# A change to a kernel

A Trainium2 kernel in Tile. Each change is traced through the code before it is run; then its result is given, and at the end why.

## The inputs

From the reference program:

~~~python
D_MODEL = 1024
BATCH = 1
SEQ = 512
DEPTH = 2
N_MIXERS = 3
POOL_WINDOWS = (2, 4, 8, 16)
POOL_GROUPS = len(POOL_WINDOWS)
POOL_GROUP_DIM = D_MODEL // POOL_GROUPS
SGU_CHUNK = 128
SGU_WIDTH = D_MODEL
SGU_HEAD_DIM = 128
SGU_HEADS = SGU_WIDTH // SGU_HEAD_DIM
MLA_HEADS = 16
MLA_Q_LORA = 256
MLA_KV_LORA = 128
MLA_NOPE = 128
MLA_ROPE = 64
MLA_V = 128
ROPE_THETA = 10000.0
Q_BLOCK = 128
D_FF = 4 * D_MODEL
RMS_EPS = 1e-6
LN_EPS = 1e-5
MAX_POS_OFFSET = 4096
N_POOL_LAYERS = len(range(0, DEPTH, N_MIXERS))
N_SGU_LAYERS = len(range(1, DEPTH, N_MIXERS))
N_MLA_LAYERS = len(range(2, DEPTH, N_MIXERS))
kernel_name = 'hybrid_pool_sgu_mla_decoder'
~~~

The reference program's inputs, by name, type and shape:

~~~text
x: float32 [1, 512, 1024]
c: float32 [1, 1024]
positions: int32 [1, 512]
ada_w: float32 [2, 1024, 6144]
ada_b: float32 [2, 6144]
norm_mix_g: float32 [2, 1024]
norm_mlp_g: float32 [2, 1024]
pool_w: float32 [1, 4, 256, 256]
pool_scale: float32 [1, 1024]
sgu_w_in: float32 [1, 1024, 2048]
sgu_ln_g: float32 [1, 1024]
sgu_ln_b: float32 [1, 1024]
sgu_w_s: float32 [1, 8, 128, 128]
sgu_b_s: float32 [1, 8, 128]
sgu_w_out: float32 [1, 1024, 1024]
mla_w_dq_dkv: float32 [0, 1024, 448]
mla_q_norm_g: float32 [0, 256]
mla_kv_norm_g: float32 [0, 128]
mla_w_uq: float32 [0, 256, 3072]
mla_w_ukv: float32 [0, 128, 4096]
mla_w_o: float32 [0, 2048, 1024]
mlp_w1: float32 [2, 1024, 4096]
mlp_w2: float32 [2, 4096, 1024]
final_g: float32 [1024]
~~~

## The kernel

This version passes the check below. Parts that the changes do not touch are left out, as marked.

~~~python
from contextlib import ExitStack
import concourse.bass as bass
import concourse.tile as tile
from concourse import mybir
from concourse._compat import with_exitstack
F32 = mybir.dt.float32
F32R = mybir.dt.float32r
AF = mybir.ActivationFunctionType
ALU = mybir.AluOpType
PSUM = bass.MemoryType.PSUM
PE = mybir.EngineType.PE
P = 128
D = 1024
S = 512
KD = D // P
NT = S // P
HEADS = 8
RMS_EPS = 1e-6
LN_EPS = 1e-5
SWEEP = 7
LATE = 5
LINE = 128
SHIFT = {"o": 64, "q": 0, "g": 0}
BASE = 32
V_C, V_ADAB, V_MIX, V_MLP, V_N = 0, 8, 104, 120, 136
def c_sc(n, k):
    return 24 * n + 2 * k
def c_sh(n, k):
    return 24 * n + 2 * k + 1
def c_g(n, k):
    return 24 * n + 16 + k
LOADS = """
# ... lines 33 to 35 left out
WORK = """
    cab edge sq0 rowc sq2 sq3 sq1V rms m20 m22 rowp m21 m23 gt11 fin2 bandr gm2 win2 we2 gt10 pd2 win1 m12
    pr2 win3 m10 gc1 m11 bc1 ad21 m13 gm0 ad20 sm23 fin1 m33 we1 pd1 win0 m01 sm22 m02 m00 m03 pr1 ad10
    fin0 pd0 m32 gm3 m30 we0 pr0 m31 fin3 sm10 pd3 ad11 we3 sm21 sm11 hi0 pr3 sm20 ad00 sm13 sm12 sm01
    ad01 sm02 sm03 n00 tn2 sm00 tn0 ad30 s3 ad31 n01 sm30 sm31 sm33 sm32 td2 tot td0 tn3 nf0 n21 n11 tn1
    diag td3 td1 lo0
"""
GM = [0, 2, 3]
GT = [1]
BUSY = {"rowc": 10, "gm2": 7, "win2": 3, "gm3": 2, "rb": 2, "sweep": 4}
EARLY = 2
COLUMNS = (0, 1, 2, 3, 5, 9, 12, 14, 17, 21, 25, 29, 34, 38, 42, 46, 57, 58, 58, 59, 59, 60, 60, 61)
A_PARTS = (6, 8, 10, 15)
@with_exitstack
def decoder_kernel(ctx: ExitStack, tc: tile.TileContext, xtok, vecs, rows, fgrow, ada0, adag, ada1, pool_w, w1s, w1, w1f, w1b, w2, w2e, w_v, w_u, w_o, wsT, lnp, bs, out):
    nc = tc.nc
    V, A, G, T = nc.vector, nc.scalar, nc.gpsimd, nc.tensor
    ctx.enter_context(tc.manual_schedule(engines={PE}))
    big = ctx.enter_context(tc.tile_pool(name="big", bufs=1))
    w4 = ctx.enter_context(tc.tile_pool(name="w4", bufs=3))
    wts = ctx.enter_context(tc.tile_pool(name="wts", bufs=5))
    cp = ctx.enter_context(tc.tile_pool(name="cp", bufs=1))
    sm = ctx.enter_context(tc.tile_pool(name="sm", bufs=3))
    ps = ctx.enter_context(tc.tile_pool(name="ps", bufs=4, space=PSUM))
    xz = ctx.enter_context(tc.tile_pool(name="xz", bufs=4, space=PSUM))
    ALL = slice(None)
    tok = [slice(P * t, P * t + P) for t in range(NT)]
    def shift(pool, words):
        if words % LINE:
            pool.tile([P, words % LINE], F32, name="shift", tag=f"shift{len(shifts)}", bufs=1)
            shifts.append(words)
    shifts = []
    def f32(t):
        return t.bitcast(F32)
    def bank(name, pool=None):
        pool = pool or ps
        return pool.tile([P, S], F32, name=name, tag="mm" if pool is ps else "xz")
    vec = cp.tile([P, V_N], F32, name="vec")
    nc.sync.dma_start(vec, vecs)
    ones = cp.tile([P, P], F32, name="ones")
    V.memset(ones, 1.0)
    mhalf = cp.tile([P, 4], F32, name="mhalf")
    G.memset(mhalf, -0.5)
    ident = cp.tile([P, P], F32, name="ident")
    G.memset(ident, 0.0)
    G.affine_select(out=ident, in_=ident, compare_op=ALU.not_equal, fill=1.0, base=0, pattern=[[-1, P]], channel_multiplier=1)
    mods = [cp.tile([P, 48], F32, name=f"mods{i}") for i in range(2)]
    scl = [[cp.tile([P, KD], F32, name=f"scl{i}{n}") for n in range(2)] for i in range(2)]
    GAP = 16
    shift(big, BASE - GAP)
    def hparts(gap):
        t = big.tile([P, 2 * KD * S + GAP], F32R, name="hb", tag="hb")
        return t[:, GAP - gap : GAP - gap + 2 * KD * S].rearrange("p (h k s) -> p h k s", h=2, k=KD)
    h_ = [hparts(GAP)]
    shift(big, LINE - GAP)
    x_ = [big.tile([P, 2, D], F32, name=f"x{h}", tag=f"x{h}") for h in range(2)]
    shift(big, GAP)
    cb = big.tile([P, D], F32, name="cb")
    gb_ = [big.tile([P, D], F32, name="gb", tag="gb")]
    def X(t):
        return x_[t // 2][:, t % 2]
    def H(k, c):
        return h_[0][:, 0, k, c], h_[0][:, 1, k, c]
    shift(sm, 64)
    def mod(i, c):
        return mods[i][:, c : c + 1]
    def raw4(src):
        r = w4.tile([P, D], F32, name="raw", tag="w4")
        nc.sync.dma_start(r, src)
        return r
    def wtile(tag, dt=F32R):
        return wts.tile([P, D], dt, name=tag, tag=tag)
    def wpair():
        return wtile("wh"), wtile("wl")
    latest = [None]
    def split(r, n=1):
        h, l = wpair()
        latest[0] = h
        for q in range(n):
            c = slice(D // n * q, D // n * (q + 1))
            A.activation(h[:, c], r[:, c], AF.Copy)
            V.tensor_tensor(l[:, c], r[:, c], f32(h[:, c]), ALU.subtract)
        return h, l
    def cut(hl_, *ix):
        return hl_[0][ix], hl_[1][ix]
    def mm3(o, w, m, first, last, two=None, **kw):
        (wh, wl), (mh, ml) = w, m
        T.matmul(o, wl, mh, start=first, stop=False, **kw)
        T.matmul(o, wh, ml, start=False, stop=False, **kw)
        for c in (slice(0, two), slice(two, None)) if two else (ALL,):
            T.matmul(o[:, c], wh, mh[:, c], start=False, stop=last and c.stop is None, **kw)
    def finish_mods(i, b, pm):
        V.tensor_tensor(mods[i][:, 2 * b : 2 * b + 2], pm, vec[:, V_ADAB + 48 * i + 2 * b : V_ADAB + 48 * i + 2 * b + 2], ALU.add)
        n, q = divmod(b, 12)
        if q < 8:
            g0 = (V_MIX, V_MLP)[n] + 8 * i + q
            V.scalar_tensor_tensor(scl[i][n][:, q : q + 1], mod(i, 2 * b), 1.0, vec[:, g0 : g0 + 1], ALU.add, ALU.mult)
    pmv = {}
    def ada_load(src, get):
        r = get()
        nc.sync.dma_start(r, src)
        return r
    def ada_tile(i, t, r, late=False):
        b, j = divmod(t, 2)
        if j == 0:
            pmv[i, b] = sm.tile([P, 2], F32, name="pmv", tag="pmv")
        if late:
            A.activation(pmv[i, b][:, j : j + 1], f32(latest[0])[:, 0:1], AF.Copy)
        V.scalar_tensor_tensor(r, r, 1.0, cb, ALU.mult, ALU.mult, accum_out=pmv[i, b][:, j : j + 1])
        if j == 1:
            finish_mods(i, b, pmv.pop((i, b)))
    def get_gb():
        return big.tile([P, D], F32, name="ada", tag="gb")
    def late_gb():
        r = get_gb()
        A.activation(r[:, 0:1], f32(latest[0])[:, 0:1], AF.Copy)
        return r
    def get4():
        return w4.tile([P, D], F32, name="ada", tag="w4")
    h32, xd = [], []
    dram = ctx.enter_context(tc.tile_pool(name="dram", bufs=1, space=bass.MemoryType.DRAM))
    def spill(h, queue=G):
        xd.append(dram.tile([P, 2, D], F32, name=f"xd{h}{len(h32)}"))
        queue.dma_start(xd[h], x_[h])
    def spread_cols(cols, name):
        po = bank("pb")[0:KD, 0:P]
        T.transpose(po, cols, ident)
        r = sm.tile([KD, P], F32, name="line", tag="line", bufs=1)
        A.activation(r, po, AF.Copy)
        line = dram.tile([KD, P], F32, name=name)
        G.dma_start(line, r)
        gb_[0] = big.tile([P, D], F32, name="gb", tag="gb")
        G.dma_start(gb_[0], line.rearrange("(o k) p -> o (k p)", o=1).to_broadcast([P, D]))
    def power(v, n):
        r = sm.tile([P, n], F32, name="rr", tag=f"rr{n}")
        G.tensor_tensor(r, v, mhalf[:, 0:n], ALU.pow)
        return r
    def rsqrt(src, mul, eps, n):
        v = sm.tile([P, n], F32, name="rv", tag=f"rv{n}")
        V.tensor_scalar(v, src, mul, eps, ALU.mult, ALU.add)
        return power(v, n)
    with (
        tc.tile_pool(name="st", bufs=1) as st,
        tc.tile_pool(name="st2", bufs=2) as st2,
        tc.manual_schedule(engines={mybir.EngineType.DVE, mybir.EngineType.Activation, mybir.EngineType.SP}),
    ):
        row = st.tile([P, D], F32, name="row")
        for r in range(3):
            (nc.sync, nc.scalar)[r > 0].dma_start(row[32 * r : 32 * r + 1], rows[r : r + 1])
        W = P + 16
        band = st.tile([P, 2, 4, W], F32, name="band")
# ... lines 187 to 193 left out
        edge = st.tile([P, 16], F32, name="edge")
        for t in range(16):
            V.memset(edge[:, t : t + 1], 1.0 / (t + 1))
        def edges():
            for g in range(4):
                win = 2 << g
                m = band[:, 0, g, : win - 1]
                V.scalar_tensor_tensor(m, edge[:, : win - 1], float(win), m, ALU.mult, ALU.mult)
            m = band.rearrange("p n g w -> p (n g) w")[:, :, 0:P]
            V.tensor_tensor(m, m, ident.unsqueeze(1).to_broadcast([P, 8, P]), ALU.subtract)
        ss = cp.tile([P, NT], F32, name="ss")
        sqs = {e: st.tile([P, D], F32, name=f"sq{j}") for j, e in enumerate((V, A))}
        def squares(out, t, c, on):
            j = sqs[on][:, 0 : c.stop - c.start]
            if on is A:
                A.activation(j, X(t)[:, c], AF.Square, scale=D**-0.5, accum_out=out)
            else:
                V.scalar_tensor_tensor(j, X(t)[:, c], 1.0 / D, X(t)[:, c], ALU.mult, ALU.mult, accum_out=out)
        ca = st.tile([P, KD], F32, name="ca")
        A.activation(ca, vec[:, V_C : V_C + KD], AF.Silu)
        cab = st.tile([P, KD, P], F32, name="cab")
        psb = st.tile([P, D], F32, name="psb")
        def busy(name, o, what=None):
            what = cab.rearrange("p k c -> p (k c)") if what is None else what
            n = min(256, what.shape[-1])
            for _ in range(BUSY.get(name, 0)):
                T.matmul(o[:, 0:n], ones, what[:, 0:n], start=True, stop=True)
        def spread_row(o, r, f):
            for n in range(2):
                pc = bank("pc")
                if (r, n) == (0, 0):
                    busy("rowc", pc, ones)
                T.matmul(pc, ones[32 * r : 32 * r + 1, :], row[32 * r : 32 * r + 1, S * n : S * n + S], start=True, stop=True)
                A.activation(o[:, S * n : S * n + S], pc, f)
        bandr = st.tile([P, NT, 4, W], F32, name="bandr")
        rt = []
        def rms():
            v0 = sm.tile([P, NT], F32, name="rv4", tag="rv4")
            V.tensor_scalar(v0, ss, RMS_EPS, None, ALU.add)
            rt.append(power(v0, NT))
        def bands():
            for t in range(NT):
                A.activation(bandr[:, t], band[:, 1 if t else 0], AF.Copy, scale=rt[0][:, t : t + 1])
        slots = [(w4, "w4")] * 3 + [(wts, "wh"), (wts, "wl")] * 5
        tiles, taken, nslot = {}, {tag: [] for tag in ("w4", "wh", "wl")}, [0]
        queue = LOADS.split()
        pw = st.tile([P, KD, 256], F32, name="pw")
        def places(name):
            kind = name.rstrip("0123456789")
            if kind == "n" and int(name[1]) > 1:
                return slots[0:1]
            return [slots[(nslot[0] + j) % len(slots)] for j in range({"ag": 2, "m": 1, "gt": 1, "n": 1}.get(kind, 0))]
        def load(name):
            kind, d = name.rstrip("0123456789"), [int(c) for c in name if c.isdigit()]
            for j, (pool, tag) in enumerate(places(name)):
                r = pool.tile([P, D], F32, name="ada", tag=tag) if pool is w4 else wtile(tag, F32)
                src = {"ag": lambda g: adag[GM.index(g), j], "m": lambda g, q: ada0[4 * g + q], "gt": lambda g, q: ada0[32 + 2 * GT.index(g) + q], "n": lambda k, q: ada0[16 + 2 * k + q]}[kind]
                nc.sync.dma_start(r, src(*d))
                tiles[name, j] = r, tag, len(taken[tag])
# ... lines 253 to 262 left out
        def loads():
            def free(pool, tag):
                bufs = 3 if pool is w4 else 5
                return len(taken[tag]) < bufs or taken[tag][-bufs]
            while queue and all(free(*at) for at in places(queue[0])):
                load(queue.pop(0))
        def take(name, j=0):
            r, tag, n = tiles.pop((name, j))
            taken[tag][n] = True
            return r
        def column(name, out):
            r = take(name)
            V.scalar_tensor_tensor(r, r, 1.0, cb, ALU.mult, ALU.mult, accum_out=out)
        b0 = st.tile([P, KD], F32, name="b0")
        pm4 = [sm.tile([P, 4], F32, name="pm4", tag=f"pm4{g}", bufs=1) for g in range(4)]
        pmg = [sm.tile([P, 2], F32, name="pmg", tag=f"pmg{g}", bufs=1) for g in range(4)]
        def m(g, j):
            column(f"m{g}{j}", pm4[g][:, j : j + 1])
        def fin(g):
            win = 2 << g
            c, k = slice(4 * g, 4 * g + 4), slice(2 * g, 2 * g + 2)
            V.tensor_tensor(mods[0][:, c], pm4[g], vec[:, V_ADAB + c.start : V_ADAB + c.stop], ALU.add)
            V.scalar_tensor_tensor(scl[0][0][:, k], mods[0][:, c.start : c.stop : 2], 1.0, vec[:, V_MIX + k.start : V_MIX + k.stop], ALU.add, ALU.mult)
            sh = mods[0][:, c.start + 1 : c.stop : 2]
            V.scalar_tensor_tensor(b0[:, k], sh, win * (1.0 / win), sh, ALU.mult, ALU.subtract)
        pgs, dgs = {}, {}
        def gm(g):
            po = pgs[g] = bank("pg", xz)[:, 0:256]
            busy(f"gm{g}", po)
            for j in range(2):
                r = take(f"ag{g}", j).rearrange("p (k c) -> p k c", k=4)
                for k in range(4):
                    T.matmul(po, cab[:, 4 * j + k], r[:, k], start=(j + k == 0), stop=False)
            T.matmul(po, ones[32:33, :], row[32:33, 256 * g : 256 * g + 256], start=False, stop=True)
        def gt(g, j):
            column(f"gt{g}{j}", pmg[g][:, j : j + 1])
        def gc(g):
            pm = pmg[g]
            dg = dgs[g] = st2.tile([P, 2, P], F32, name="dgg", tag="dgg")
            V.tensor_tensor(pm, pm, vec[:, V_ADAB + c_g(0, 2 * g) : V_ADAB + c_g(0, 2 * g) + 2], ALU.add)
            for j in range(2):
                A.activation(dg[:, j], ident, AF.Copy, scale=pm[:, j : j + 1])
        def bc(g):
            pgs[g] = bank("pg", xz)[:, 0:256]
            T.matmul(pgs[g], ones, dgs.pop(g), start=True, stop=True)
        def we(g):
            gp = st2.tile([P, 256], F32, name="gp", tag="gp")
            V.tensor_tensor(gp, pgs.pop(g), psb[:, 256 * g : 256 * g + 256], ALU.mult)
            c = slice(2 * g, 2 * g + 2)
            V.tensor_tensor(pw[:, c], pw[:, c], gp.unsqueeze(1).to_broadcast([P, 2, 256]), ALU.mult)
        pqs, pds, pos = {}, {}, {}
        def windows(g):
            for k in (2 * g, 2 * g + 1):
                po = pqs[k] = bank("pq")
                if k % 2 == 0:
                    busy(f"win{g}", po)
                for t in range(NT):
                    n = P if t == NT - 1 else W
                    T.matmul(po[:, P * t : P * t + n], X(t)[:, P * k : P * k + P], bandr[:, t, g, 0:n], start=(t == 0), stop=(t == NT - 1), skip_group_check=True)
        def pooled(g):
            for k in (2 * g, 2 * g + 1):
                pds[k] = st2.tile([P, S], F32, name="pd", tag=f"pd{k % 2}")
                A.activation(pds[k], pqs.pop(k), AF.Identity, bias=b0[:, k : k + 1], scale=scl[0][0][:, k : k + 1])
        def product(g):
            for h in range(2):
                po = pos[g, h] = bank("po", xz).rearrange("p (t c) -> p t c", t=2)
                for q in range(2):
                    t = 2 * h + q
                    for j in range(2):
                        T.matmul(po[:, q], pds[2 * g + j][:, P * t : P * t + P], pw[:, 2 * g + j], start=(j == 0), stop=(j == 1))
        xf = st.tile([P, KD, S], F32, name="xf")
        ssg = st.tile([P, NT, 4], F32, name="ssg")
        def add(g, h):
            c = slice(256 * g, 256 * g + 256)
            V.tensor_tensor(x_[h][:, :, c], x_[h][:, :, c], pos.pop((g, h)), ALU.add)
        def sums_of(g, t, on=A):
            squares(ssg[:, t, g : g + 1], t, slice(256 * g, 256 * g + 256), on)
        pxs = {}
        def turn(g):
            for k in (2 * g, 2 * g + 1):
                pxs[k] = bank("px")
            for h in range(2):
                for k in (2 * g, 2 * g + 1):
                    for t in (2 * h, 2 * h + 1):
                        T.transpose(pxs[k][:, P * t : P * t + P], X(t)[:, P * k : P * k + P], ident)
        def turned(g):
            for k in (2 * g, 2 * g + 1):
                A.activation(xf[:, k], pxs.pop(k), AF.Copy)
        wk = {}
        pm2 = {}
        def n_(k, j):
            if k not in pm2:
                pm2[k] = sm.tile([P, 2], F32, name="pm2", tag="pmv")
            column(f"n{k}{j}", pm2[k][:, j : j + 1])
        def n_fin(k):
            for q in range(2):
                c, b = c_sc(1, k) + q, V_ADAB + c_sc(1, k) + q
                A.activation(mod(0, c), pm2[k][:, q : q + 1], AF.Identity, bias=vec[:, b : b + 1])
            g = vec[:, V_MLP + k : V_MLP + k + 1]
            A.activation(scl[0][1][:, k : k + 1], mod(0, c_sc(1, k)), AF.Identity, scale=g, bias=g)
        def sweep_load(k):
            r = st2.tile([P, D], F32, name="raw", tag="raw")
            nc.sync.dma_start(r[:, 0 : P * SWEEP], w1s[k])
            wk[k] = [r[:, 0 : P * SWEEP]]
        def sweep_hi(k):
            wk[k] += [t[:, LINE - GAP : LINE - GAP + P * SWEEP] for t in wpair()]
            A.activation(wk[k][1], wk[k][0], AF.Copy)
        def sweep_lo(k):
            V.tensor_tensor(wk[k][2], wk[k][0], f32(wk[k][1]), ALU.subtract)
        s3 = sm.tile([P, NT], F32, name="s3", tag="s3", bufs=1)
        diag = st.tile([P, NT, P], F32, name="diag")
        ht, rbs = {}, []
        def sum3():
            V.tensor_reduce(s3, ssg[:, :, 0:3], mybir.AxisListType.X, ALU.add)
            V.tensor_scalar(s3, s3, RMS_EPS, None, ALU.add)
        def tot():
            V.tensor_tensor(s3, s3, ssg[:, :, 3], ALU.add)
            rt.append(power(s3, NT))
        def spread_norms():
            rbs.append(bank("rb", xz))
            busy("rb", rbs[0])
            for t in range(NT):
                r = rt[1][:, t : t + 1]
                if t % 2:
                    V.tensor_scalar(diag[:, t], ident, r, None, ALU.mult)
                else:
                    A.activation(diag[:, t], ident, AF.Copy, scale=r)
                T.matmul(rbs[0][:, tok[t]], ones, diag[:, t], start=True, stop=True)
        def norm_hi(k):
            t = ht[k] = st2.tile([P, S], F32, name="ht", tag="ht")
            V.scalar_tensor_tensor(t, xf[:, k], scl[0][1][:, k : k + 1], rbs[0], ALU.mult, ALU.mult)
            A.activation(H(k, ALL)[0], t, AF.Identity, bias=mod(0, c_sh(1, k)))
        def norm_lo(k):
            h, l = H(k, ALL)
            V.scalar_tensor_tensor(l, ht.pop(k), mod(0, c_sh(1, k)), f32(h), ALU.add, ALU.subtract)
        work = dict(
            rowc=lambda: spread_row(cb, 0, AF.Silu),
            rowp=lambda: spread_row(psb, 2, AF.Copy),
            cab=lambda: V.tensor_copy(cab, ca.unsqueeze(2).to_broadcast([P, KD, P])),
            sq=lambda t, on=A: squares(ss[:, t : t + 1], t, slice(0, D), on),
            sm=sums_of, rms=rms, edge=edges, bandr=bands, m=m, n=n_, nf=n_fin, fin=fin, gm=gm, gt=gt, gc=gc, bc=bc, we=we,
            win=windows, pd=pooled, pr=product, ad=add, tn=turn, td=turned, s=lambda _: sum3(), tot=tot,
            diag=spread_norms, hi=sweep_hi, lo=sweep_lo,
        )
        loads()
        for op in WORK.split():
# ... lines 409 to 411 left out
            loads()
        sweep = [bank("po", xz) for _ in range(SWEEP - 4)] + [bank("po") for _ in range(4)]
        busy("sweep", sweep[0])
        for k in range(KD):
            norm_hi(k)
            if k + 1 < KD:
                queue += [n for n in (f"n{k + 1}0", f"raw{k + 1}", f"n{k + 1}1") if n not in LOADS]
                loads()
                if f"n{k + 1}0" not in WORK:
                    n_(k + 1, 0)
                norm_lo(k)
                sweep_hi(k + 1)
                if f"n{k + 1}1" not in WORK:
                    n_(k + 1, 1)
                n_fin(k + 1)
                sweep_lo(k + 1)
            else:
                norm_lo(k)
            (xh, xl), (wh, wl) = H(k, ALL), wk[k][1:]
            fs = [slice(P * f, P * f + P) for f in range(SWEEP)]
            for f in range(EARLY):
                T.matmul(sweep[f], wl[:, fs[f]], xh, start=(k == 0), stop=False)
                T.matmul(sweep[f], wh[:, fs[f]], xh, start=False, stop=False)
            for f in range(EARLY):
                T.matmul(sweep[f], wh[:, fs[f]], xl, start=False, stop=(k == KD - 1))
            for f in range(EARLY, SWEEP):
                two = S // 2 if (k, f) == (KD - 1, SWEEP - 1) else None
                mm3(sweep[f], ((wh[:, fs[f]], wl[:, fs[f]])), (xh, xl), k == 0, k == KD - 1, two)
        for h in range(2):
            spill(h, nc.scalar)
    vy = ctx.enter_context(tc.tile_pool(name="vy", bufs=1))
    def ytile(name):
        return vy.tile([P, NT, D], F32, name=name, tag="y")
    ORDER = (1, 5, 6, 3, 7, 2, 4)
    IN_X = (1, 6, 7, 4)
    CHAIN = {5: (0, 1), 6: (1, 1), 4: (1, 0)}
    def parts(o, a):
        A.activation(o[0], a, AF.Copy)
        V.tensor_tensor(o[1], a, f32(o[0]), ALU.subtract)
    FROM = (2, 1)
    def mlp(i, first, extra, last, ending):
        with (
            tc.tile_pool(name="gq", bufs=3) as gq,
            tc.tile_pool(name="su", bufs=1) as su,
            tc.tile_pool(name="pad0", bufs=1) as pad0,
            tc.tile_pool(name="op", bufs=2) as op,
            tc.tile_pool(name="pad1", bufs=1) as pad1,
            tc.tile_pool(name="w2p", bufs=3) as w2p,
            tc.tile_pool(name="hx", bufs=1) as hx,
        ):
# ... lines 462 to 464 left out
            def y(t, dh):
                if not y_:
                    y_.append(ytile("y"))
                return y_[0][:, t, S * dh : S * dh + S]
            def square(t):
                A.activation(t, t, AF.Square)
            def new_g(c, j):
                g[c, j] = gq.tile([P, 4, S], F32, name="g", tag="g")
            def put(f, po):
                c, q = divmod(f, 8)
                j, p = divmod(q, 4)
                if p == 0:
                    new_g(c, j)
                t = g[c, j][:, p]
                A.activation(t, po, AF.Relu)
                square(t)
            def quad(c, r, j):
                return g[c, j].rearrange("p a (h r t) -> p a h r t", h=2, r=2)[:, :, :, r]
            def f_prep(u):
                c, f = u
                return split(raw4(w1[8 * c + f] if i == 0 else w1f[8 * c + f]))
            def f_run(u, w):
                c, f = u
                po = bank("po")
                wv = w[0].rearrange("p (k c) -> p k c", k=KD), w[1].rearrange("p (k c) -> p k c", k=KD)
                n = 256
                for t in range(0, S, n):
                    for k in range(KD):
                        mm3(po[:, t : t + n], cut(wv, ALL, k), H(k, slice(t, t + n)), k == 0, k == KD - 1)
                put(8 * c + f, po)
            sums_a = {}
            def a_parts(step):
                blocks = [[H(slice(4 * j, 4 * j + 4), slice(256 * r, 256 * r + 256)) for j in range(2)] for r in range(2)]
                def operand(pool, tag):
                    o = pool.tile([P, 2, 4, 256], F32R, name="as", tag=tag)
                    return o[:, 0], o[:, 1]
                def difference(p, q):
                    t, u = (r.rearrange("p (k c) -> p k c", k=4) for r in (get_gb(), get4()))
                    for n, o in enumerate((t, u)):
                        V.tensor_tensor(o, f32(p[n]), f32(q[n]), ALU.subtract)
                    V.tensor_tensor(t, t, u, ALU.add)
                    return t
                if step == 0:
                    sums_a.update({1: blocks[0][0], 2: blocks[0][1], 4: blocks[1][1]})
                    shift(hx, LINE - GAP)
                    m, o = 5, operand(hx, "hx")
                    sums_a["t"] = difference(blocks[1][0], blocks[1][1])
                elif step < 3:
                    m, o = (6, operand(big, "x0")) if step == 1 else (3, operand(big, "x1"))
                    for q in range(2):
                        V.tensor_tensor(sums_a["t"], sums_a["t"], f32(blocks[0][step - 1][q]), ALU.subtract if step == 1 else ALU.add)
                else:
                    m, o = 7, blocks[1][0]
                    sums_a["t"] = difference(blocks[0][0], blocks[1][0])
                parts(o, sums_a["t"] if step < 2 else sums_a.pop("t"))
                sums_a[m] = o
            def a_sums(step):
                def a(r, j):
                    return h32[0][:, 4 * j : 4 * j + 4, 256 * r : 256 * r + 256]
                def operand(pool, tag):
                    t = pool.tile([P, 2, 4, 256], F32R, name="as", tag=tag)
                    return t[:, 0], t[:, 1]
                def minus(o, p, q):
                    V.tensor_tensor(o, p, q, ALU.subtract)
                first, half = slice(0, 256), slice(256, 512)
                if step == 0:
                    sums_a.update({1: H(slice(0, 4), first), 2: H(slice(4, 8), first), 4: H(slice(4, 8), half)})
                    shift(hx, LINE - GAP)
                    minus(a(1, 1), a(1, 0), a(1, 1))
                    m, o = 5, operand(hx, "hx")
                elif step == 1:
                    minus(a(1, 1), a(1, 1), a(0, 0))
                    m, o = 6, operand(big, "x0")
                elif step == 2:
                    minus(a(0, 0), a(0, 0), a(1, 0))
                    V.tensor_tensor(a(1, 1), a(1, 1), a(0, 1), ALU.add)
                    m, o = 3, operand(big, "x1")
                else:
                    m, o = 7, H(slice(0, 4), half)
                parts(o, a(0, 0) if m == 7 else a(1, 1))
                sums_a[m] = o
            blks = {}
            def quad_at(c, j):
                return 2 * (c - FROM[i]) + j + i * 2 * (4 - FROM[0])
            def blk(c, j, r, n):
                if (c, j, r, n) not in blks:
                    blks[c, j, r, n] = raw4(w1b[quad_at(c, j), r, n])
                return blks[c, j, r, n]
            def s_prep(u):
                c, j, m = u
                def b(r, n):
                    return blk(c, j, r, n)
                def add(o, r, n):
                    G.dma_start(o, w1b[quad_at(c, j), r, n], accum_op=ALU.add)
# ... lines 559 to 568 left out
                more = {1: (c, j, 0, 1), 5: (c, j, 1, 1), 3: (c, j, 1, 0), 7: (*nxt, 0, 0), 2: (*nxt, 0, 1), 4: (*nxt, 1, 1)}.get(m)
                if more and more[0] < 4:
                    blk(*more)
                return w
            XS, ZS = [], []
            def s_run(u, w):
# ... lines 575 to 581 left out
                po = banks[0].rearrange("p (a t) -> p a t", a=2)
                wv = w[0].rearrange("p (k c) -> p k c", k=4), w[1].rearrange("p (k c) -> p k c", k=4)
                for f in range(2):
                    for k in range(4):
                        mm3(po[:, f], cut(wv, ALL, k, slice(P * f, P * f + P)), cut(sums_a[m], ALL, k), start and f + k == 0, stop and f + k == 4, skip_group_check=True)
                def block(r, n):
                    return g[c, j][:, 2 * n : 2 * n + 2, 256 * r : 256 * r + 256]
# ... lines 589 to 601 left out
            held = {}
            def by_dma(c):
                return (i, c) != (0, 0)
            def b_of(c, r, n, chain=False):
                kw = dict(name="bt", tag="bt", bufs=1) if chain else dict(name="b", tag="b", bufs=2)
                t = w2p.tile([P, 4, S], F32, **kw)
                nc.sync.dma_start(t, w2[i, c, r, n])
                return t
            def b_add(t, c, r, n):
                G.dma_start(t, w2[i, c, r, n], accum_op=ALU.add)
            def p_prep(u):
                c, m = u
                B = held
                def s_tile(name):
                    return su.tile([P, 4, 2, P], F32, name=name, tag=name)
                if m == 1:
                    wb = B["t"] = b_of(c, 0, 0, True)
                    a = quad(c, 0, 0)
                elif m == 5:
                    wb = B["t"]
                    if not by_dma(c):
                        B["b12"] = b_of(c, 0, 1)
                        V.tensor_tensor(wb, wb, B["b12"], ALU.add)
                    a = B["s"] = s_tile("s")
                    V.tensor_tensor(a, quad(c, 1, 0), quad(c, 1, 1), ALU.subtract)
                elif m == 6:
                    wb = B["t"]
                    if not by_dma(c):
                        B["b22"] = b_of(c, 1, 1)
                        V.tensor_tensor(wb, wb, B["b22"], ALU.add)
                    a = B["s"]
                    V.tensor_tensor(a, a, quad(c, 0, 0), ALU.subtract)
                    B["u"] = s_tile("u")
                    V.tensor_tensor(B["u"], quad(c, 0, 0), quad(c, 1, 0), ALU.subtract)
                elif m == 3:
                    if by_dma(c):
                        wb = b_of(c, 1, 1)
                        B["b12"] = b_of(c, 0, 1)
                    else:
                        wb = B.pop("b22")
                    a = B.pop("s")
                    V.tensor_tensor(a, quad(c, 0, 1), a, ALU.add)
                elif m == 7:
                    wb = B.pop("b12")
                    a = B.pop("u")
                elif m == 2:
                    wb = b_of(c, 1, 0)
                    a = quad(c, 0, 1)
                else:
                    wb = B.pop("t")
                    a = quad(c, 1, 1)
                oh = op.tile([P, 4, 2, P], F32R, name="oh", tag="oh")
                ol = op.tile([P, 4, 2, P], F32R, name="ol", tag="ol")
                parts((oh, ol), a)
                w = [split(wb[:, 2 * q : 2 * q + 2].rearrange("p a b -> p (a b)")) for q in range(2)]
                nxt = {1: 5, 5: 6, 6: 4}.get(m)
                if nxt == 4 or nxt and by_dma(c):
                    b_add(wb, c, *CHAIN[nxt])
                if m == 3:
                    b_add(B["b12"], c, 1, 1)
                return (oh, ol), w
            narrow = [False]
            XB, ZB = {}, {}
            TAKES = {1: (0, 0), 5: (1, 1), 6: (0, 1), 3: (0, 1), 7: (1, 1), 2: (0, 0), 4: (1, 0)}
            seen = set()
            def fold(t, dh):
                c = slice(S * dh, S * dh + S)
                V.tensor_tensor(y(t, dh), y(t, dh), gb_[0][:, c], ALU.mult)
                V.tensor_tensor(X(t)[:, c], X(t)[:, c], y(t, dh), ALU.add)
            def p_run(u, ready):
# ... lines 672 to 679 left out
                for p in range(4):
                    wv = cut(w[p // 2], ALL, slice(S * (p % 2), S * (p % 2) + S))
                    for hf in halves:
                        two = S // 2 if narrow[0] and p == 3 and hf else None
                        mm3(banks[hf], cut(o, ALL, p, hf), wv, start and p == 0, stop and p == 3, two, skip_group_check=True)
                minus = m in (6, 7)
                for hf in halves:
# ... lines 687 to 695 left out
            def q_prep(u):
# ... lines 697 to 701 left out
                if t < 2:
                    oh = op.tile([P, KD, P], F32R, name="qh", tag="oh")
                    ol = op.tile([P, KD, P], F32R, name="ql", tag="ol")
                else:
                    o = w2p.tile([P, 2, KD, P], F32R, name="qo", tag="b", bufs=2)
                    oh, ol = o[:, 0], o[:, 1]
                for j in range(2):
                    k = slice(4 * j, 4 * j + 4)
                    parts((oh[:, k], ol[:, k]), g[3, j][:, :, tok[t]])
                kept[t] = oh, ol
                return kept[t]
            kept = {}
            def q_run(u, o):
# ... lines 715 to 719 left out
                for c in range(0, S, n):
                    po = bank("pm", xz)
                    for k in range(KD):
                        w = cut(wq[dh][k // 2], ALL, slice(S * (k % 2) + c, S * (k % 2) + c + n))
                        two = S // 2 if narrow[0] and k == KD - 1 and n == S else None
                        mm3(po[:, 0:n], cut(o, ALL, k), w, k == 0, k == KD - 1, two)
                    last(t, S * dh + c, n, po[:, 0:n], None if end else y(t, dh))
                if dh and t == 2:
                    ending()
            done = first(put)
            units = [("f", (0, f)) for f in range(done, 8)]
            for c in range(3):
                if c + 1 < FROM[i]:
                    fs, lead, step = [("f", (c + 1, f)) for f in range(8)], 3, (1,) * 7
                else:
                    fs, lead, step = [("s", (c + 1, j, m)) for j in range(2) for m in ORDER], 3, (2, 2, 2, 2, 2, 1, 0)
                units += fs[0:lead]
                fs = fs[lead:]
                for m, n in zip(ORDER, step):
                    units.append(("p", (c, m)))
                    units += fs[0:n]
                    fs = fs[n:]
            units += [("q", (dh, t)) for dh in range(2) for t in range(NT)]
            prep = {"f": f_prep, "s": s_prep, "p": p_prep, "q": q_prep}
            run = {"f": f_run, "s": s_run, "p": p_run, "q": q_run}
            def items(kind, u):
                return {"f": 1, "s": 1, "p": 2, "q": 4 if u[1] == 0 else 0}[kind]
            def ahead(n):
                if i == 0 and ("s", (FROM[0], 0, 1)) not in units[: n + 5]:
                    return min(n + 3, len(units))
                m, s = n + 1, items(*units[n])
                while m < len(units) and m < n + 5:
                    s += items(*units[m])
                    if s > 5 and m > n + 1:
                        break
                    m += 1
                return m
            ready = {}
            extra, at = list(extra), 0
            for n, (kind, u) in enumerate(units):
                for m in range(n, ahead(n)):
                    if m not in ready:
                        ready[m] = prep[units[m][0]](units[m][1])
                while at < len(extra) and extra[at][0] <= n:
                    extra[at][1]()
                    at += 1
                if i == 0 and n in A_PARTS:
                    a_parts(A_PARTS.index(n))
                narrow[:] = [units[n + 1 : n + 2] and (units[n + 1][0] in "sf" or i and units[n + 1] == ("q", (1, NT - 1)))]
                run[kind](u, ready[n])
                if i and kind == "f":
                    a_sums(u[1] - 4)
                if u == (3, 1, 4):
                    reload()
    sums = {}
    def gated(t, c0, n, src, y=None):
        tmp = sm.tile([P, S], F32, name="tmp", tag="tmp")[:, 0:n]
        xt = X(t)[:, c0 : c0 + n]
        if y is not None:
            V.tensor_tensor(y, y, src, ALU.add)
        V.tensor_tensor(tmp, src if y is None else y, gb_[0][:, c0 : c0 + n], ALU.mult)
        V.tensor_tensor(xt, xt, tmp, ALU.add)
        if t not in sums:
            sums[t] = sm.tile([P, 4], F32, name="sums", tag=f"sums{t}", bufs=1), []
# ... lines 784 to 790 left out
    def rms(t):
        return power(sums.pop(t)[0][:, 3:4], 1)
    def normed(hf, i, n):
        xs = []
        for r in range(2):
            t = w4.tile([P, D], F32, name="xs", tag="w4")
            A.activation(t, X(2 * hf + r), AF.Copy, scale=rms(2 * hf + r))
            xs.append(t)
        c = slice(256 * hf, 256 * hf + 256)
        for k in range(0, KD, 2):
            px = bank("px")
            for q in range(2):
                for r in range(2):
                    T.transpose(px[:, 256 * q + P * r : 256 * q + P * r + P], xs[r][:, P * (k + q) : P * (k + q) + P], ident)
            tt = h32[0][:, k : k + 2, c] if h32 else sm.tile([P, 2, 256], F32, name="tt", tag="tmp")
            for q in range(2):
                a, b = scl[i][n][:, k + q : k + q + 1], mod(i, c_sh(n, k + q))
                if q:
                    A.activation(tt[:, q], px[:, 256:512], AF.Identity, bias=b, scale=a)
                else:
                    V.tensor_scalar(tt[:, q], px[:, 0:256], a, b, ALU.mult, ALU.add)
            parts(H(slice(k, k + 2), c), tt)
    def reload():
        for h in range(2):
            x_[h] = big.tile([P, 2, D], F32, name=f"x{h}", tag=f"x{h}")
            G.dma_start(x_[h], xd[h])
        xd.clear()
        if h32:
            load_fg()
    def first0(put):
        for f in range(SWEEP):
            put(f, sweep[f])
        return SWEEP
    def column_at(q):
        return (0, 40 + q) if q < 8 else (1, q - 8)
    def modulation(q, get):
        return lambda: ada_tile(*column_at(q), ada_load(ada1[q], get))
    def modulation_late(q, n, get):
        r = []
        return [(n, lambda: r.append(ada_load(ada1[q], get))), (n + 4, lambda: ada_tile(*column_at(q), r[0], True))]
    def ending0():
        h_[0] = hparts(0)
        normed(0, 1, 0)
    ex = [(n, modulation(q, get4)) for q, n in enumerate(COLUMNS[:8])]
    for q in range(8, 16):
        ex += modulation_late(q, COLUMNS[q], get_gb)
    ex += [(52, lambda: spread_cols(mods[0][:, c_g(1, 0) : c_g(1, 0) + KD], "gain0"))]
    ex += [(n, modulation(q, get4)) for q, n in enumerate(COLUMNS) if q >= 16]
    mlp(0, first0, ex, gated, ending0)
    def blocks(src):
        w = [split(raw4(src[q].rearrange("p a b -> p (a b)"))) for q in range(4)]
        return lambda k: cut(w[k // 2], ALL, slice(S * (k % 2), S * (k % 2) + S))
    with (
        tc.tile_pool(name="lp", bufs=1) as lp,
        tc.tile_pool(name="up", bufs=8) as up,
        tc.tile_pool(name="gp", bufs=8) as gp,
        tc.tile_pool(name="ur", bufs=2) as ur,
    ):
        v4 = ytile("v")
        vt = [v4[:, t].rearrange("p (a b) -> p a b", a=2) for t in range(NT)]
        lnt = lp.tile([P, 2, D], F32, name="lnt")
        wb = lp.tile([P, 2, HEADS, P], F32, name="wsbs")
# ... lines 853 to 858 left out
        for ch in range(2):
            wv = blocks(w_v[ch])
            for hf in range(2):
                ts = (2 * hf, 2 * hf + 1)
                pos = {t: bank("po", xz) for t in ts}
                for k in range(KD):
                    for t in ts:
                        mm3(pos[t], H(k, tok[t]), wv(k), k == 0, k == KD - 1)
                    if k == LATE and (ch, hf) == (0, 0):
                        normed(1, 1, 0)
                for t in ts:
                    A.activation(vt[t][:, ch], pos[t], AF.Gelu)
        for t in range(NT):
            v = vt[t]
            stt = sm.tile([P, 2, V.BN_STATS_DIM], F32, name="stt", tag="stt")
            for ch in range(2):
                V.bn_stats(stt[:, ch, :], v[:, ch])
            ag = sm.tile([P, V.BN_AGGR_DIM], F32, name="ag", tag="ag")
            V.bn_aggr(ag, stt)
            r = rsqrt(ag[:, 1:2], 1.0, LN_EPS, 1)
            V.tensor_scalar(v, v, ag[:, 0:1], r, ALU.subtract, ALU.mult)
            for n, op in ((0, ALU.mult), (1, ALU.add)):
                V.tensor_tensor(v, v, lnt[:, n].rearrange("p (a b) -> p a b", a=2), op)
        u, gt, wu = {}, {}, {}
        ex = [modulation(q, get4) for q in range(24, 32)]
        ex += [lambda: spread_cols(mods[1][:, c_g(0, 0) : c_g(0, 0) + KD], "gainm")]
        ex += [modulation(q, get4) for q in range(32, 40)]
        def do_u(n):
            for q in range(n, min(n + 3, KD)):
                if q not in wu:
                    r = ur.tile([P, D], F32, name="ur", tag="ur")
                    nc.sync.dma_start(r, w_u[q])
                    wu[q] = split(r)
            po = bank("po")
            wv = wu[n][0].rearrange("p (k c) -> p k c", k=KD), wu[n][1].rearrange("p (k c) -> p k c", k=KD)
            for k in range(KD):
                mm3(po, cut(wv, ALL, k), H(k, ALL), k == 0, k == KD - 1)
            u[n] = up.tile([P, S], F32, name="u", tag="u")
            A.activation(u[n], po, AF.Gelu)
            for _ in range(3):
                if ex:
                    ex.pop(0)()
        def do_mix(hd):
            po = bank("po", xz)
# ... lines 903 to 906 left out
            V.tensor_tensor(p4, p4, wb[:, 1, hd, :].unsqueeze(1).to_broadcast([P, 4, P]), ALU.add)
            V.tensor_tensor(u[hd], po, u[hd], ALU.mult)
            h = gp.tile([P, S], F32R, name="gth", tag="gth")
            l = gp.tile([P, S], F32R, name="gtl", tag="gtl")
            A.activation(h, u[hd], AF.Copy)
            V.tensor_tensor(l, u[hd], f32(h), ALU.subtract)
            gt[hd] = h, l
        for op in "u0 u1 u2 u3 m0 u4 m1 m2 u5 m3 m4 u6 m5 u7 m6 m7".split():
            (do_u if op[0] == "u" else do_mix)(int(op[1]))
        ex += [modulation(q, get4) for q in range(40, 48)]
        h_[0] = hparts(GAP)
        h32.append(ytile("h32").rearrange("p t d -> p (t d)").rearrange("p (k s) -> p k s", k=KD))
        for dh in range(2):
            wo = blocks(w_o[dh])
            early = 6 if dh == 0 else KD
            pos = {}
            for t, ks in ((0, range(early)), (1, range(early)), (0, range(early, KD)), (1, range(early, KD)), (2, range(KD)), (3, range(KD))):
                if t not in pos:
                    pos[t] = bank("po", xz)
                for k in ks:
                    mm3(pos[t], cut(gt[k], ALL, tok[t]), wo(k), k == 0, k == KD - 1)
                if KD - 1 in ks:
                    gated(t, S * dh, S, pos[t])
                    for _ in range(2):
                        if ex:
                            ex.pop(0)()
                    if dh == 1 and t == 2:
                        normed(0, 1, 1)
                        spill(0)
    def first1(put):
# ... lines 937 to 940 left out
        for hf in range(2):
            c = slice(256 * hf, 256 * hf + 256)
            for f in range(n):
                for k in range(KD):
                    mm3(pos[f][:, c], cut(wf[f], ALL, k), H(k, c), k == 0, k == KD - 1)
                if f == n - 2 and hf == 0:
                    normed(1, 1, 1)
                    spill(1)
# ... lines 949 to 952 left out
    def load_fg():
        fgb.append(w4.tile([P, D], F32, name="fgb", tag="w4"))
        nc.sync.dma_start(fgb[0], fgrow.rearrange("(o a) -> o a", o=1).to_broadcast([P, D]))
    def last1(t, c0, n, src, y):
        gated(t, c0, n, src, y)
        end = c0 + n == D
        c = slice(c0, c0 + n)
        if t < NT - 1:
            if end:
                r = rms(t)
                for j in range(2):
                    c = slice(S * j, S * j + S)
                    V.scalar_tensor_tensor(X(t)[:, c], X(t)[:, c], r, fgb[0][:, c], ALU.mult, ALU.mult)
                    nc.sync.dma_start(out[t, :, j], X(t)[:, c])
        elif not end:
            V.tensor_tensor(X(t)[:, c], X(t)[:, c], fgb[0][:, c], ALU.mult)
        else:
            r = rms(t)
            A.activation(X(t)[:, 0:S], X(t)[:, 0:S], AF.Copy, scale=r)
            nc.scalar.dma_start(out[t, :, 0], X(t)[:, 0:S])
            V.scalar_tensor_tensor(X(t)[:, c], X(t)[:, c], r, fgb[0][:, c], ALU.mult, ALU.mult)
            V.tensor_scalar(X(t)[:, S:c0], X(t)[:, S:c0], r, None, ALU.mult)
            nc.sync.dma_start(out[t, :, 1], X(t)[:, S:D])
    ex = [x for q in range(8) for x in modulation_late(48 + q, 8 + 5 * q, late_gb if q == 0 else get_gb)]
    ex += [(48, lambda: spread_cols(mods[1][:, c_g(1, 0) : c_g(1, 0) + KD], "gain1"))]
    mlp(1, first1, ex, last1, lambda: None)
def _ada_columns():
    tiles = []
    for n in range(2):
        sh, sc, g = (8 * (3 * n + m) for m in range(3))
        for k in range(KD):
            tiles += [sc + k, sh + k]
        tiles += [g + k for k in range(KD)]
    return tiles
def _lay_out(inp):
    import numpy as np
    def f(name):
        return np.asarray(inp[name], dtype=np.float32)
    def cols(v):
        return v.reshape(-1, P).T
    def fmajor(w, ct):
        return w.reshape(KD, P, -1, ct).transpose(2, 1, 0, 3).reshape(-1, P, KD * ct)
    def halves(w):
        return w.reshape(4, 2, P, 2, S).transpose(3, 0, 2, 1, 4)
# ... lines 997 to 1009 left out
    w1 = f("mlp_w1")
    d["w1s"] = w1[0].reshape(KD, P, -1)[:, :, 0 : P * SWEEP]
    d["w1"] = fmajor(w1[0][:, : 2 * D], P)
    d["w1f"] = fmajor(w1[1][:, :D], P)
# ... lines 1014 to 1026 left out
def kernel(**inputs):
    import concourse.bacc as _bacc
    from concourse.bass_utils import run_bass_kernel_spmd as _run
    nc = _bacc.Bacc("TRN2", target_bir_lowering=False, num_devices=1, dynamic_dma_scratch_size=8192)
    arrays, args = {}, []
    for name, a in _lay_out(inputs).items():
        arrays[f"in_{name}"] = a
        args.append(nc.dram_tensor(f"in_{name}", a.shape, mybir.dt.from_np(a.dtype), kind="ExternalInput").ap())
    args.append(nc.dram_tensor("out_0", (4, P, 2, S), F32, kind="ExternalOutput").ap())
# ... lines 1036 to 1041 left out
~~~

## The check

Each version is built for the chip and then run in the instruction-level simulator with its race detector on. The run must end, and the outputs must be finite and agree with the reference within bounds. A version can fail by a data race, a semaphore race, a deadlock, NaN or inf, wrong values, a read of memory that it has not written, or a refusal by the build. The simulator fills memory that was never written with NaN and refuses most reads of bytes that still belong to an earlier tile. Tile gives a tile its slot at its first write; tiles of one tag take their slots in the order in which the code first writes them, while other ready work may be reordered; a deadlock over slots is found when the kernel is built. The race detector takes semaphore waits and drains, with what follows from them, as order. Queue order serves between TensorE's matmuls and transposes, except in the row-tile case below; on another engine it does not order a compute instruction's write after an earlier compute instruction's read, whatever the distance. It also counts as data races, when nothing orders them, two engines on one PSUM bank and 32-partition quadrant, reads included; two matmuls from different row tiles of one tiling mode into one bank and quadrant; and two Pool instructions in which different Q7 cores both read or both write the same 16 partitions, the cores being counted from each operand's start partition. A wait on an engine's compute instruction covers its earlier compute instructions. Most reads of SBUF or PSUM bytes last written under another tensor's name are refused, padding included.

## Change 1, to the kernel above

~~~diff
--- before.py
+++ after.py
@@ -44,7 +44,7 @@
 GT = [1]
 BUSY = {"rowc": 10, "gm2": 7, "win2": 3, "gm3": 2, "rb": 2, "sweep": 4}
 EARLY = 2
-COLUMNS = (0, 1, 2, 3, 5, 9, 12, 14, 17, 21, 25, 29, 34, 38, 42, 46, 57, 58, 58, 59, 59, 60, 60, 61)
+COLUMNS = (0, 1, 2, 3, 5, 9, 12, 14, 17, 21, 25, 29, 33, 37, 41, 45, 49, 55, 56, 57, 57, 58, 58, 58)
 A_PARTS = (6, 8, 10, 15)
 @with_exitstack
 def decoder_kernel(ctx: ExitStack, tc: tile.TileContext, xtok, vecs, rows, fgrow, ada0, adag, ada1, pool_w, w1s, w1, w1f, w1b, w2, w2e, w_v, w_u, w_o, wsT, lnp, bs, out):
@@ -118,9 +118,10 @@
         return h, l
     def cut(hl_, *ix):
         return hl_[0][ix], hl_[1][ix]
-    def mm3(o, w, m, first, last, two=None, **kw):
+    def mm3(o, w, m, first, last, two=None, half=None, **kw):
         (wh, wl), (mh, ml) = w, m
-        T.matmul(o, wl, mh, start=first, stop=False, **kw)
+        for c in (slice(0, half), slice(half, None)) if half else (ALL,):
+            T.matmul(o[:, c], wl, mh[:, c], start=first and not c.start, stop=False, **kw)
         T.matmul(o, wh, ml, start=False, stop=False, **kw)
         for c in (slice(0, two), slice(two, None)) if two else (ALL,):
             T.matmul(o[:, c], wh, mh[:, c], start=False, stop=last and c.stop is None, **kw)
@@ -435,14 +436,14 @@
             for f in range(EARLY):
                 T.matmul(sweep[f], wh[:, fs[f]], xl, start=False, stop=(k == KD - 1))
             for f in range(EARLY, SWEEP):
-                two = S // 2 if (k, f) == (KD - 1, SWEEP - 1) else None
-                mm3(sweep[f], ((wh[:, fs[f]], wl[:, fs[f]])), (xh, xl), k == 0, k == KD - 1, two)
+                mm3(sweep[f], ((wh[:, fs[f]], wl[:, fs[f]])), (xh, xl), k == 0, k == KD - 1)
         for h in range(2):
             spill(h, nc.scalar)
     vy = ctx.enter_context(tc.tile_pool(name="vy", bufs=1))
     def ytile(name):
         return vy.tile([P, NT, D], F32, name=name, tag="y")
     ORDER = (1, 5, 6, 3, 7, 2, 4)
+    ORDER2 = (1, 2, 5, 6, 3, 7, 4)
     IN_X = (1, 6, 7, 4)
     CHAIN = {5: (0, 1), 6: (1, 1), 4: (1, 0)}
     def parts(o, a):
@@ -490,7 +491,8 @@
                 n = 256
                 for t in range(0, S, n):
                     for k in range(KD):
-                        mm3(po[:, t : t + n], cut(wv, ALL, k), H(k, slice(t, t + n)), k == 0, k == KD - 1)
+                        half = n // 2 if i == 0 and (c, f, t, k) == (0, SWEEP, 0, 0) else None
+                        mm3(po[:, t : t + n], cut(wv, ALL, k), H(k, slice(t, t + n)), k == 0, k == KD - 1, half=half)
                 put(8 * c + f, po)
             sums_a = {}
             def a_parts(step):
@@ -631,12 +633,14 @@
                         V.tensor_tensor(wb, wb, B["b22"], ALU.add)
                     a = B["s"]
                     V.tensor_tensor(a, a, quad(c, 0, 0), ALU.subtract)
+                    if by_dma(c):
+                        B["b12"] = b_of(c, 0, 1)
+                        b_add(B["b12"], c, 1, 1)
                     B["u"] = s_tile("u")
                     V.tensor_tensor(B["u"], quad(c, 0, 0), quad(c, 1, 0), ALU.subtract)
                 elif m == 3:
                     if by_dma(c):
                         wb = b_of(c, 1, 1)
-                        B["b12"] = b_of(c, 0, 1)
                     else:
                         wb = B.pop("b22")
                     a = B.pop("s")
@@ -657,7 +661,7 @@
                 nxt = {1: 5, 5: 6, 6: 4}.get(m)
                 if nxt == 4 or nxt and by_dma(c):
                     b_add(wb, c, *CHAIN[nxt])
-                if m == 3:
+                if m == 3 and not by_dma(c):
                     b_add(B["b12"], c, 1, 1)
                 return (oh, ol), w
             narrow = [False]
@@ -732,10 +736,10 @@
                 if c + 1 < FROM[i]:
                     fs, lead, step = [("f", (c + 1, f)) for f in range(8)], 3, (1,) * 7
                 else:
-                    fs, lead, step = [("s", (c + 1, j, m)) for j in range(2) for m in ORDER], 3, (2, 2, 2, 2, 2, 1, 0)
+                    fs, lead, step = [("s", (c + 1, j, m)) for j in range(2) for m in ORDER], 3, (1, 2, 3, 2, 2, 1, 0)
                 units += fs[0:lead]
                 fs = fs[lead:]
-                for m, n in zip(ORDER, step):
+                for m, n in zip(ORDER2, step):
                     units.append(("p", (c, m)))
                     units += fs[0:n]
                     fs = fs[n:]
@@ -832,10 +836,10 @@
         h_[0] = hparts(0)
         normed(0, 1, 0)
     ex = [(n, modulation(q, get4)) for q, n in enumerate(COLUMNS[:8])]
-    for q in range(8, 16):
+    for q in range(8, 17):
         ex += modulation_late(q, COLUMNS[q], get_gb)
-    ex += [(52, lambda: spread_cols(mods[0][:, c_g(1, 0) : c_g(1, 0) + KD], "gain0"))]
-    ex += [(n, modulation(q, get4)) for q, n in enumerate(COLUMNS) if q >= 16]
+    ex += [(53, lambda: spread_cols(mods[0][:, c_g(1, 0) : c_g(1, 0) + KD], "gain0"))]
+    ex += [(n, modulation(q, get4)) for q, n in enumerate(COLUMNS) if q >= 17]
     mlp(0, first0, ex, gated, ending0)
     def blocks(src):
         w = [split(raw4(src[q].rearrange("p a b -> p (a b)"))) for q in range(4)]
@@ -882,7 +886,7 @@
         u, gt, wu = {}, {}, {}
         ex = [modulation(q, get4) for q in range(24, 32)]
         ex += [lambda: spread_cols(mods[1][:, c_g(0, 0) : c_g(0, 0) + KD], "gainm")]
-        ex += [modulation(q, get4) for q in range(32, 40)]
+        ex += [modulation(q, get4) for q in range(32, 34)]
         def do_u(n):
             for q in range(n, min(n + 3, KD)):
                 if q not in wu:
@@ -913,7 +917,7 @@
             gt[hd] = h, l
         for op in "u0 u1 u2 u3 m0 u4 m1 m2 u5 m3 m4 u6 m5 u7 m6 m7".split():
             (do_u if op[0] == "u" else do_mix)(int(op[1]))
-        ex += [modulation(q, get4) for q in range(40, 48)]
+        ex += [modulation(q, get4) for q in range(34, 48)]
         h_[0] = hparts(GAP)
         h32.append(ytile("h32").rearrange("p t d -> p (t d)").rearrange("p (k s) -> p k s", k=KD))
         for dh in range(2):
@@ -974,7 +978,7 @@
             V.tensor_scalar(X(t)[:, S:c0], X(t)[:, S:c0], r, None, ALU.mult)
             nc.sync.dma_start(out[t, :, 1], X(t)[:, S:D])
     ex = [x for q in range(8) for x in modulation_late(48 + q, 8 + 5 * q, late_gb if q == 0 else get_gb)]
-    ex += [(48, lambda: spread_cols(mods[1][:, c_g(1, 0) : c_g(1, 0) + KD], "gain1"))]
+    ex += [(58, lambda: spread_cols(mods[1][:, c_g(1, 0) : c_g(1, 0) + KD], "gain1"))]
     mlp(1, first1, ex, last1, lambda: None)
 def _ada_columns():
     tiles = []
~~~

### Trace

1. The diff, in order.
 - COLUMNS: 24 issue positions for the modulation loads in block 0.
 - mm3: optional `half`, splitting the first product over PSUM columns, with new start flags.
 - Sweep: the `two` split of the last matmul is dropped.
 - ORDER2: a new product order for the `p` units only.
 - f_run: `half = 128` for one matmul of unit (0, 7).
 - p_prep: `b12` load and accumulate move from m=3 to m=6 where `by_dma(c)`; w2p tag "b", 2 slots.
 - Unit list: step becomes (1, 2, 3, 2, 2, 1, 0) and `p` follows ORDER2; tags g, b, bt, oh, ol, wh, wl.
 - Late modulations cover q=8..16 (tag gb); gain0 spread moves 52 to 53, and q>=17 uses w4.
 - SGU: `ex` has 2 instead of 8 loads after gainm, then 14 instead of 8.
 - gain1 spread moves from unit 48 to 58.

2. COLUMNS. Early: 0,1,2,3,5,9,12,14. Late q=8..16: 17,21,25,29,33,37,41,45,49. Rest: 55,56,57,57,58,58,58. That is 8+9+7=24. `extra` is walked by `while at < len(extra) and extra[at][0] <= n`, so it must rise. It reads load 17, use 21, load 21, use 25, ..., load 49, use 53, spread 53, then 55 and up. The order rises throughout. Each gb tile (1 slot) is read by its `ada_tile` before the next `get_gb` writes. The `difference` in a_parts also takes gb, at units 6 and 15, and its last use is in step 3 at 15, before 17.

3. Does gain0 arrive in time? Block 0 has 1 + 15 + 21 + 21 + 8 = 66 units. The `q` units start at 58, and X is reloaded after unit (3,1,4), number 56. `fold` and `gated` touch X, so neither belongs before 57. The spread at 53 precedes them. The columns it reads are q=0..7, long finished.

4. mm3 with `half`. For `half=None` the slice is ALL, whose start is None, so `not c.start` is True and the start flag equals `first`. For half=128, first=True, t=0: columns 0:128 carry start=True, and columns 128:256 have c.start=128, hence start=False. The Trainium skill (PSUM page) says `first_mm` clears the bits over the whole 2 KiB bank on the quadrants written, and a matmul without it overwrites where the bit is clear. Both cover 128 output partitions, so 128:256 is overwritten with fresh data. TensorE matmuls complete in program order. The next products accumulate over all 256 columns. The numbers are unchanged.

5. Does the group check object to start=False on columns no start has covered? `windows` and `s_run` do this kind of thing with `skip_group_check=True`; the f_run call does not pass it. The existing `two` split passes without it, but there each half lies inside columns already started. What the check compares is not shown, and the Trainium skill does not say. This stays an open risk that no printed line shows to fail.

6. Sweep: without `two`, the last product is one 512-column matmul with stop=True. Same sum.

7. Unit list. The s list has 14 entries: lead 3 plus 1+2+3+2+2+1+0=11 makes 14. The f list has 8: lead 3, then five ones. Nothing is lost.

8. p_prep under (1,2,5,6,3,7,4). m=1 makes B["t"]; m=2 uses its own `b_of(c, 1, 0)` and quad(c,0,1); m=5 makes "s"; m=6 makes "b12" and "u"; m=3 pops "s"; m=7 pops "b12" and "u"; m=4 pops "t". Every key exists when read. With by_dma false (block 0, c=0), m=5 makes b12, m=6 makes b22, m=3 pops b22 and then accumulates onto b12, guarded by `if m == 3 and not by_dma(c)`. Otherwise b12 is w2[0,1] plus w2[1,1], accumulated exactly once. The "t" chain 1→5→6→4 is unaffected by m=2.

9. Tag "b", two slots. By_dma case: m=2 tile, b12 at m=6, then m=3's `b_of(c, 1, 1)` needs the m=2 slot, whose last reader is m=2's split. Other case: m=2, b12, b22; b22 needs the same release. At the end, the q tiles for t=2,3 follow the splits of m=3 and m=7. The split outputs go to wh/wl, freed by earlier PE work. The DMA accumulate follows its load through tile tracking, as a wait on the completion, which is what the skill's DMA page demands.

10. Tag "g", three slots. g[1,1] takes the slot of g[0,0], last read in the prep of m=6. Block 0 units are: 0 f7, 1-3 f, 4 p1, 5 f3, 6 p2, 7 f4, 8 p5, 9 f5, 10 p6. `ahead(7)` gives 10, so p6's prep is written after f4's `new_g` and Relu. Previously it came before. Does this lock? After the first block only PE is under manual schedule. p6's reads of g[0,0] are DVE work needing "s" from p5's prep (already written), the "u" slot, and p5's oh from p1's slot, freed by matmuls at unit 4. None needs the Relu into g[1,1]. PE does f4, p5 and f5 into other banks meanwhile. The blocked Relu may stand aside while ready work goes on, so the release is reached.

11. The s phase: s(c+1,1,1) now runs before p6, with only s(c+1,1,2nd) between. `ahead` allows up to n+5 with items 1+1+2, so p6 is prepared before that run. The s operands depend on a_parts at 6, 8, 10, 15. Step 3 overwrites H(0..3, 256:512); the last f unit (1,7) is number 13, before 15.

12. p_run is partly left out. TAKES maps 1 and 2 to (0,0), 5 and 7 to (1,1), 6 and 3 to (0,1). If X carries 1,6,7,4 as in IN_X, product 2 stands alone and fits between 1 and 5, before 5 and 3 share their bank. Start flags and bank lookup are in the hidden lines; no guess is made.

13. SGU extras. The list holds 8+1+2=11 against 24 pops, so the list is empty before the 14 are added. Those feed normed(0,1,1), which reads mods[1] columns 24..39, that is q=32..47. Gated calls: four in dh=0, then t=0,1,2 in dh=1, seven calls of two pops, 14. The pops precede `if dh == 1 and t == 2`. This closes exactly, with no slack. Pair order also holds: q=34 is column 26, an even j=0.

14. gain1 at 58. Block 1 appears to start at f4 (`a_sums(u[1] - 4)`), so it has 4+63+8=75 units. The c=2 pass spans 46..66, reload follows unit 65, and `fold` needs X after it. The last late use is at 47, so gb is free. 58 precedes 66. At 58 the transpose needs one ps bank and finished columns.

15. Weighing. No printed line shows a fault. The riskiest new access is the start=False write to columns 128:256, closed for values by the bank-wide bit clear. The g slot reuse before p6's prep closes because only PE is manual. The remaining doubt is the group check and the hidden p_run. The forecast is a pass.

Verdict before the run: it passes the check (chance of passing: 77 in 100).

### Result

The version passed the check.

## Why change 1 passed

A near version read memory that it had not written, or went out of bounds:

~~~text
RuntimeError: Attempt to read data for sbuf tensor mods1_90 (id: 11) accessed memory that's uninitialized
~~~

From that version to this one:

~~~diff
--- before.py
+++ after.py
@@ -45,5 +45,5 @@
 BUSY = {"rowc": 10, "gm2": 7, "win2": 3, "gm3": 2, "rb": 2, "sweep": 4}
 EARLY = 2
-COLUMNS = (0, 1, 2, 3, 5, 9, 12, 14, 17, 21, 25, 29, 34, 38, 42, 46, 57, 57, 58, 58, 58, 58)
+COLUMNS = (0, 1, 2, 3, 5, 9, 12, 14, 17, 21, 25, 29, 33, 37, 41, 45, 49, 55, 56, 57, 57, 58, 58, 58)
 A_PARTS = (6, 8, 10, 15)
 @with_exitstack
@@ -837,8 +837,8 @@
         normed(0, 1, 0)
     ex = [(n, modulation(q, get4)) for q, n in enumerate(COLUMNS[:8])]
-    for q in range(8, 16):
+    for q in range(8, 17):
         ex += modulation_late(q, COLUMNS[q], get_gb)
-    ex += [(52, lambda: spread_cols(mods[0][:, c_g(1, 0) : c_g(1, 0) + KD], "gain0"))]
-    ex += [(n, modulation(q, get4)) for q, n in enumerate(COLUMNS) if q >= 16]
+    ex += [(53, lambda: spread_cols(mods[0][:, c_g(1, 0) : c_g(1, 0) + KD], "gain0"))]
+    ex += [(n, modulation(q, get4)) for q, n in enumerate(COLUMNS) if q >= 17]
     mlp(0, first0, ex, gated, ending0)
     def blocks(src):
@@ -885,5 +885,5 @@
                 V.tensor_tensor(v, v, lnt[:, n].rearrange("p (a b) -> p a b", a=2), op)
         u, gt, wu = {}, {}, {}
-        ex = [modulation(q, get4) for q in range(22, 32)]
+        ex = [modulation(q, get4) for q in range(24, 32)]
         ex += [lambda: spread_cols(mods[1][:, c_g(0, 0) : c_g(0, 0) + KD], "gainm")]
         ex += [modulation(q, get4) for q in range(32, 34)]
~~~

The easiest place to break is the deadline of the modulation columns. `column_at` sends q = 8 to 55 to `mods[1]` column q - 8. `ending0` calls `normed(0, 1, 0)`, which for k = 0 to 7 reads `scl[1][0]` and `mod(i, c_sh(n, k + q))`, so it needs columns 0 to 15, that is q = 8 to 23. Block 0 has 66 units, its `q` units start at 58, and `if dh and t == 2` calls `ending()` at unit 64. `COLUMNS` now has 24 entries, the last at 58, and the extras of a unit are written before its run. All 16 columns are therefore written in time.

The near version shows what this prevents. Its `COLUMNS` had 22 entries, so q = 22 and 23, columns 14 and 15, moved to `range(22, 32)` in the gated-unit section. The code writes those after `normed(0, 1, 0)`. The k = 7 activation takes `mod(1, 15)` as its bias, and the message names tensor `mods1_90`; the exact read is likely that one.

The rule is the check's refusal of memory never written, met here by code order. The later group is also met: 14 extras remain and 7 gated calls pop 14 before `normed(0, 1, 1)`, which needs q = 32 to 47.

On a chip. No chip run of this version is shown, and a pass in the simulator leaves that open.

The trace in hindsight. The forecast was right. The trace missed the deadline that the near version broke: step 2 checked that `COLUMNS` has 24 rising positions and that gb is free, and step 3 checked only the gain0 columns. Neither asked whether q = 22 and 23 precede `normed(0, 1, 0)` at unit 64. Step 13 made the right kind of check for the second group, 14 pops against 14 extras. The result settles step 5's open doubt: the check accepts `start=False` on columns 128:256 without `skip_group_check=True`. It also settles the slot question of step 10 as far as the build goes. Step 12 rested on left-out lines of `p_run` and gave the bank order only as a supposition; the pass shows only that no fault was found there.

To carry over. When loads of per-column parameters are moved between phases, list which columns each consumer reads and check that the last producer is written before the first consumer, not only that the total count and the order are right.
